# A change to a kernel

A Trainium2 kernel in raw Bass. Each change is traced through the code before it is run; then its result is given, and at the end why.

## The inputs

From the reference program:

~~~python
D_MODEL = 1024
BATCH = 1
SEQ = 256
DEPTH = 1
DEC_BATCH = 8
DEC_SEQ = 1
PAST_LEN = 2048
PAGE_SIZE = 128
HEAD_DIM = 64
ATT_HEADS = 8
ATT_W = ATT_HEADS * HEAD_DIM
MEM_HEADS = 4
MEM_W = MEM_HEADS * HEAD_DIM
CONV_W = D_MODEL // 4
MIX_W = ATT_W + CONV_W + MEM_W
PROJ_W = 3 * ATT_W + MEM_W + 3 * CONV_W
N_MEM = 256
CONV_K = 3
MOBA_BLOCK = 256
MOBA_TOPK = 3
Q_BLOCK = 128
N_EXPERTS = 32
TOP_K = 4
D_FF = D_MODEL
SWIGLU_LIMIT = 7.0
SWIGLU_ALPHA = 1.702
EXPERT_BLOCK = 128
LN_EPS = 1e-5
DN_ALPHA = (2 * DEPTH) ** 0.25
DN_BETA = (8 * DEPTH) ** -0.25
kernel_name = 'moba_shortconv_memxattn_moe_step'
~~~

The reference program's inputs, by name, type and shape:

~~~text
x_prompt: float32 [1, 256, 1024]
x_sample: float32 [8, 1, 1024]
cache_k: float32 [1, 160, 128, 8, 64]
cache_v: float32 [1, 160, 128, 8, 64]
cache_mem_k: float32 [1, 8, 256, 4, 64]
cache_mem_v: float32 [1, 8, 256, 4, 64]
state_conv: float32 [1, 8, 2, 256]
page_table: int32 [8, 16]
mem_prompt: float32 [1, 256, 1024]
w_in: float32 [1, 1024, 2560]
w_mem_kv: float32 [1, 1024, 512]
w_conv: float32 [1, 3, 256]
g_mix: float32 [1, 1024]
w_out: float32 [1, 1024, 1024]
ln1_g: float32 [1, 1024]
ln1_b: float32 [1, 1024]
w_router: float32 [1, 1024, 32]
b_router: float32 [1, 32]
w_gate_up: float32 [1, 32, 1024, 2048]
b_gate_up: float32 [1, 32, 2048]
w_down: float32 [1, 32, 1024, 1024]
b_down: float32 [1, 32, 1024]
ln2_g: float32 [1, 1024]
ln2_b: float32 [1, 1024]
~~~

## The kernel

This version passes the check below. Parts that the changes do not touch are left out, as marked.

~~~python
from contextlib import ExitStack
import concourse.bass as bass
from concourse import mybir
ALU = mybir.AluOpType
ACT = mybir.ActivationFunctionType
AX = mybir.AxisListType
F32 = mybir.dt.float32
BF16 = mybir.dt.bfloat16
I32 = mybir.dt.int32
U32 = mybir.dt.uint32
BIG = 1.0e30
PARTS = 128
class Counter:
    def __init__(self, sem):
        self.sem, self.n = sem, 0
# ... lines 16 to 19 left out
def layer_kernel(nc, x_prompt, x_sample, cache_k, cache_v, cache_mem_k, cache_mem_v, state_conv, page_table,
# ... lines 21 to 24 left out
    D = x_prompt.shape[2]
    NP = x_prompt.shape[1]
    NS = x_sample.shape[0]
    T = NP + NS
    KC = D // PARTS
    HD = 64
    HEADS = cache_k.shape[3]
    MHEADS = cache_mem_k.shape[3]
    AW = HEADS * HD
    MW = MHEADS * HD
    NMEM = mem_prompt.shape[1]
    PAGES = page_table.shape[1]
# ... lines 37 to 41 left out
    E = w_router.shape[2]
    FF = w_down.shape[2]
    TOPK = 4
    SLOTS = 32
    PAIR = 2 * SLOTS
    GROUPS = PARTS // SLOTS
    MAX_BLOCKS = E + (T * TOPK) // (SLOTS + 1)
    ENTRIES = MAX_BLOCKS + 2
    STEPS = 1 + T // SLOTS
    HALF = D // 2
    QUARTER = D // 4
    DK = FF // (2 * PARTS)
    QSCALE = HD ** -0.5
    ALPHA = 2.0 ** 0.25
    EPS = 1e-5
    LIMIT = 7.0
# ... lines 58 to 64 left out
    with ctx:
        def sb(name, shape, dt=F32):
            return ctx.enter_context(nc.sbuf_tensor(name, shape, dt))
        def sem(name):
            return ctx.enter_context(nc.semaphore(name))
# ... lines 70 to 74 left out
        x_cols = sb("x_cols", [PARTS, KC, T])
        work = sb("work", [PARTS, 2 * KC * NMEM])
        consts = sb("consts", [PARTS, CONSTS])
        small = sb("small", [PARTS, SMALLS])
        page_of = sb("page_of", [PARTS, NS], I32)
        page_row = sb("page_row", [PARTS, 2 * NS], I32)
        topi = sb("topi", [PARTS, 3, 8], U32)
        seli = sb("seli", [ROWS, 8], U32)
        rowi = sb("rowi", [PARTS, 9], I32)
# ... lines 84 to 90 stand in the diff
            a = used["c"]
            used["c"] += n
            assert used["c"] <= CONSTS
            return consts[0:rows, a:a + n]
        def scratch(n, rows=PARTS):
# ... lines 96 to 100 left out
        RA, RB = ring
# ... lines 102 to 142 left out
        expert_sum = RA[:, 2 * FF + D:2 * FF + D + KC * T].rearrange("p (j t) -> p j t", j=KC)
        ln2_gain, ln2_bias = RA[:, 6 * D:7 * D], RA[:, 7 * D:8 * D]
        rb = {"n": 0}
        def part_b(n, rows=PARTS):
            a = rb["n"]
            rb["n"] += n
            assert rb["n"] <= PAGES * AW
            return RB[0:rows, a:a + n]
        xg = part_b(HALF)
# ... lines 152 to 168 stand in the diff
        ones = const(PARTS)
        tri = const(PARTS)
        ones_b, tri_b = const(PARTS // 2).bitcast(BF16), const(PARTS // 2).bitcast(BF16)
        dist = const(3 * PARTS)
        eps = const(1)
        thresholds = const(STEPS)
        last_hot = const(1, 3 * E).bitcast(BF16)[:, 0:1]
# ... lines 176 to 215 left out
        ln_s = scratch(3 * 8).rearrange("p (c i) -> p c i", c=3)
# ... lines 217 to 220 left out
        w4 = scratch(3 * TOPK).rearrange("p (c k) -> p c k", c=3)
        w4s = scratch(3)
        chosen = part_b(3 * E // 2).bitcast(BF16).rearrange("p (c e) -> p c e", c=3)
        iota32 = scratch(E)
        nb = scratch(E)
        ends = scratch(E)
        starts = scratch(E)
        slots_g = part_b(3 * E).rearrange("p (c e) -> p c e", c=3)
        slot4 = scratch(3 * TOPK).rearrange("p (c k) -> p c k", c=3)
# ... lines 230 to 236 left out
        bias_hot = [work[0:3 * E, 5 * AW + 100 + i:5 * AW + 101 + i].bitcast(BF16)[:, 0:1] for i in range(2)]
        block_iota = work[0:1, 5 * AW + 300:5 * AW + 300 + ENTRIES]
        block_ef = work[0:1, 5 * AW + 400:5 * AW + 400 + ENTRIES]
# ... lines 240 to 244 left out
        sum_ready, sum_added = sem("token_columns_ready"), sem("token_columns_added")
        sums_zeroed, moe_ready, pieces_ready = sem("sums_zeroed"), sem("moe_rows_ready"), sem("bias_pieces")
        left_ready, weighted, weight_ready = sem("bias_left"), sem("slots_weighted"), sem("slot_weights")
        weight_summed = sem("slot_weights_summed")
        weight_turned, weight_copied = sem("slot_weights_turned"), sem("slot_weights_copied")
# ... lines 250 to 273 left out
        xgt_copied, gu_used = sem("gathered_turned_copied"), sem("gate_up_tiles_used")
        g_ready, sg_ready, hd_ready = sem("gate_clamped"), sem("sigmoid"), sem("hidden")
        hdt_ready, hdt_copied, gu_read = sem("hidden_turned"), sem("hidden_turned_copied"), sem("gate_up_read")
        dn_used, dn_copied, step_a = sem("down_tiles_used"), sem("down_copied"), sem("slot_equal")
        step_b, step_c, step_d = sem("slot_id_next"), sem("block_id_next"), sem("block_at_start")
        up_ready, bias_hot_ready, table_iota = sem("up_times_gate"), sem("bias_row_hot"), sem("block_numbers")
# ... lines 280 to 285 stand in the diff
        ring_in = [[sem("ring_a_low_in"), sem("ring_a_high_in")], [sem("ring_b_low_in"), sem("ring_b_high_in")]]
        gu_in = [sem(f"gate_up_in{k}") for k in range(KC)]
        dn_in = [sem(f"down_in{k}") for k in range(DK)]
        dve_n, pool_n = Counter(sem("dve_step")), Counter(sem("pool_step"))
        tiles = ([("small", i) for i in range(3)] + [("xt", k) for k in range(KC)] + [("proj", CQ + j) for j in range(4)] +
                 [("qs", 0)] + [("proj", CC + j) for j in range(4)] + [("mt", k) for k in range(KC)] +
# ... lines 292 to 300 left out
        TURN_FROM, TURN_PAGES = 5, 2
# ... lines 302 to 307 left out
        K_HALF = [1, 1] + [b % 2 for b in range(2, NS)]
# ... lines 309 to 326 left out
        def _(sp):
            sp.dma_start(x_rows[:, 0:2, :], x_prompt[0].rearrange("(c p) d -> p c d", p=PARTS)).then_inc(x_in, 16)
            sp.dma_start(x_rows[0:NS, 2, :], x_sample[:, 0, :]).then_inc(x_in, 16)
            with nc.allow_non_contiguous_dma(reason="page numbers, one a partition"):
                for b in range(NS):
                    sp.dma_start(page_of[:, b:b + 1],
                                 page_table[b].unsqueeze(1).broadcast_to([PAGES, PARTS // PAGES])).then_inc(pages_in, 16)
# ... lines 334 to 348 left out
            sp.dma_start(ln1_gain, ln1_g[0][None, :].broadcast_to([PARTS, D])).then_inc(ln1_in, 16)
            sp.dma_start(ln1_bias, ln1_b[0][None, :].broadcast_to([PARTS, D])).then_inc(ln1_in, 16)
# ... lines 351 to 360 left out
            sp.dma_start(ln2_gain, ln2_g[0][None, :].broadcast_to([PARTS, D])).then_inc(ln2_in, 16)
            sp.dma_start(ln2_bias, ln2_b[0][None, :].broadcast_to([PARTS, D])).then_inc(ln2_in, 16)
# ... lines 363 to 381 left out
            with sp.Fori(1, E) as e:
                last = sp.value_load(last_block[0:1, bass.ds(e - 1, 1)], min_val=0, max_val=MAX_BLOCKS - 1)
                for k in range(KC):
                    sp.wait_ge(gu_used, last * KC + (k + 1))
                    sp.dma_start(gate_up_w[:, k, :],
                                 gu_k[bass.ds(e, 1), :, k, :].rearrange("a p n -> (a p) n")).then_inc(gu_in[k], 16)
                for k in range(DK):
                    sp.wait_ge(dn_used, last * DK + (k + 1))
# ... lines 390 to 399 left out
        def _(pe):
# ... lines 401 to 621 left out
            for b in range(NS):
                out = bank[6 + b % 2]
                cols = slice(32 * (b // 4), 32 * (b // 4) + 32)
# ... lines 625 to 637 left out
                pe.matmul(out[0:32, :], po_new[:, cols], v_new, start=False, stop=True).then_inc(pv_done, 1)
# ... lines 639 to 671 left out
            for half in range(2):
                pe.wait_ge(parts_copied, half + 1)
# ... lines 674 to 695 left out
            pe.matmul(counts, ones_b[0:NS, :], c2, start=False, stop=True).then_inc(cnt_ready, 1)
            pe.wait_ge(rp_ready, 1)
            for a, row in enumerate((starts, ends)):
# ... lines 699 to 705 stand in the diff
                    rows = PARTS if c < 2 else NS
                    for half in range(2):
                        last = pe.matmul(p_gather[half * PAIR:(half + 1) * PAIR, :], slot_hot[0:rows, c, :],
                                         x_rows[0:rows, c, half * HALF:(half + 1) * HALF], start=(c == 0), stop=(c == 2))
                last.then_inc(gat_ready, 1)
# ... lines 711 to 739 stand in the diff
                pe.wait_ge(hd_ready, n + 1)
                for r in range(2):
# ... lines 742 to 827 stand in the diff
            act.dma_start(stage[0:KC, 0:PARTS], g_mix[0].rearrange("(j p) -> j p", p=PARTS)).then_inc(smalls_in, 16)
            act.dma_start(stage[0:3, 256:512], w_conv[0]).then_inc(smalls_in, 16)
            act.dma_start(stage[0:2 * NS, 512:768], state_conv[0].rearrange("b r c -> (b r) c")).then_inc(smalls_in, 16)
            for i, (kind, n) in enumerate(tiles):
# ... lines 832 to 834 left out
                if kind == "small":
                    dst, src = ((g_cols, src[:, 0:KC]), (w_cols, src[:, 0:6].rearrange("p (j i) -> p j i", j=2)),
# ... lines 837 to 853 left out
                act.activation(dst, src, ACT.Copy, scale=scale).then_inc(tile_copied, 1)
# ... lines 855 to 863 left out
            for i in range(NU + 2):
# ... lines 865 to 872 left out
                if 1 <= i <= NU:
# ... lines 874 to 879 left out
                    act.activation(probs_t, bank[2][:, :], ACT.Copy).then_inc(pt_copied, 1)
                if 2 <= i:
# ... lines 882 to 885 left out
                    act.activation(o_cols[p:p + HD, (OMEM if mem else OATT) + h // 2, 0:NP],
                                   bank[4][p:p + HD, (n % 2) * NP:(n % 2 + 1) * NP], ACT.Copy).then_inc(o_copied, 1)
                for m in pages_beside(i):
# ... lines 889 to 891 left out
                    act.activation(k_turned[m % 2][:, :], bank[(1, 5)[m % 2]][:, :], ACT.Copy).then_inc(page_copied, 1)
            act.wait_ge(page_scored, TURNED)
            wide = 2 * TURN_PAGES * HEADS
            for b in range(TURN_FROM, NS):
                src = bank[3][:, (b - TURN_FROM) * wide:(b - TURN_FROM + 1) * wide]
                dst = scores[:, :, b * HEADS:(b + 1) * HEADS].rearrange("p (c j) r -> p c j r", c=2)
                act.activation(dst[:, :, PAGES // 2 - TURN_PAGES:, :],
                               src.rearrange("p (c j r) -> p c j r", c=2, j=TURN_PAGES), ACT.Copy).then_inc(page_kept, 1)
            def layernorm_root(n, rows, c):
                act.wait_ge(res_ready, n)
                act.activation(ln_square(c)[0:rows], x_rows[0:rows, c, :], ACT.Square, bias=ln_s[0:rows, c, 2:3],
                               accum_out=ln_s[0:rows, c, 3:4]).then_inc(var_ready, 1)
# ... lines 904 to 914 left out
            act.activation(po_new, bank[5][0:NS, 320:320 + ROWS], ACT.Copy).then_inc(po_copied, 1)
# ... lines 916 to 918 left out
            act.activation(rms_p[:, 2, :], bank[5][:, 0:NP], ACT.Sqrt, bias=eps, scale=1.0 / MW).then_inc(rt_ready, 1)
# ... lines 920 to 927 left out
            for i in range(3):
# ... lines 929 to 932 left out
                act.activation(bias_down[0:rows], bias_left[0:rows, 2 * FF:2 * FF + D], ACT.Copy).then_inc(pieces_ready, 1)
            layernorm_root(1, PARTS, 0)
            layernorm_root(2, PARTS, 1)
            def x1_columns(c):
                for i in range(2):
                    act.wait_ge(x1t_ready, 2 * c + i + 1)
                    act.activation(o_cols[:, 4 * i:4 * i + 4, c * PARTS:(c + 1) * PARTS],
                                   bank[2 + i][:, :].rearrange("p (k t) -> p k t", k=4), ACT.Copy).then_inc(x1t_copied, 1)
            act.wait_ge(oc_ready, NS)
            act.activation(o_cols[:, OATT:OATT + 4, NP:T], bank[5][:, 320:320 + 4 * NS].rearrange("p (j b) -> p j b", j=4),
                           ACT.Copy).then_inc(oc_copied, 1)
            act.activation(o_cols[:, OMEM:OMEM + 2, NP:T], bank[5][:, 256:256 + 2 * NS].rearrange("p (j b) -> p j b", j=2),
                           ACT.Copy).then_inc(oc_copied, 1)
# ... lines 946 to 950 left out
            for half in range(2):
                act.wait_ge(parts_ready, half + 1)
                act.wait_ge(inverse_ready, 1)
                act.activation(sample_parts[:, half, :], bank[half][:, :], ACT.Copy, scale=rms_s).then_inc(parts_copied, 1)
# ... lines 955 to 957 left out
            act.activation(logit_parts, bank[0][:, 0:NP], ACT.Copy).then_inc(lgt_copied, 1)
            for i in range(2):
                act.wait_ge(x1t_ready, 5 + i)
                act.activation(o_cols[:, 4 * i:4 * i + 4, NP:T],
                               bank[2 + i][:, :].rearrange("p (k t) -> p k t", k=4)[:, :, 0:NS], ACT.Copy)\
                   .then_inc(x1t_copied, 1)
            act.wait_ge(xm_ready, 1)
            act.activation(w4, w4, ACT.Exp).then_inc(xe_ready, 1)
            act.wait_ge(rg_ready, 1)
            act.activation(expert_range, bank[7][0:3 * E, 0:2], ACT.Copy).then_inc(rg_copied, 1)
# ... lines 968 to 1015 stand in the diff
                act.activation(gate_up_w[0:rows, c, 0:D], x_rows[0:rows, c, :], ACT.Square, bias=ln_s[0:rows, c, 2:3],
                               accum_out=ln_s[0:rows, c, 3:4]).then_inc(fin_rt, 1)
                act.wait_ge(fin_rt, 2 * c + 1)
                act.activation(ln_s[0:rows, c, 4:5], ln_s[0:rows, c, 3:4], ACT.Sqrt, bias=eps[0:rows], scale=1.0 / D)\
                   .then_inc(fin_rt, 1)
        @block.gpsimd
        def _(pool):
            def step(instruction):
                pool.wait_ge(pool_n.sem, pool_n.on(instruction))
# ... lines 1025 to 1047 left out
            iota(slot_id, [[1, PAIR]]).then_inc(const_ready, 1)
# ... lines 1049 to 1052 left out
            def load_part(rows, b, half, part):
                width = PAGES * AW // 2
                pool.indirect_dma_start(ring[half][:, part * width:(part + 1) * width], None, rows,
                                        bass.IndirectOffsetOnAxis(ap=page_row[:, 2 * b + part:2 * b + part + 1], axis=0),
                                        bounds_check=2 * NPHYS * (PARTS // PAGES) - 1).then_inc(ring_in[half][part], 16)
# ... lines 1058 to 1095 left out
            pool.sem_inc(conv_done, 1)
            for j in range(2):
                cols = slice(j * PARTS, (j + 1) * PARTS)
                with nc.allow_non_contiguous_dma(reason="two rows of the convolution state"):
                    pool.dma_start(conv_prompt[0, 0][:, cols].rearrange("r p -> p r"), u[:, j, NP - 2:NP]).then_inc(conv_stored, 16)
                    pool.dma_start(conv_sample[0, :, 1, cols].rearrange("b p -> p b"), u[:, j, NP:T]).then_inc(conv_stored, 16)
            def load_router():
                pool.wait_ge(pv_ready, NU)
                iota(block_iota, [[1, ENTRIES]]).then_inc(table_iota, 1)
                with nc.allow_non_contiguous_dma(reason="rows of 128 bytes"):
                    pool.dma_start(w_r, w_router[0].rearrange("(k p) e -> p k e", p=PARTS)).then_inc(router_in, 16)
                pool.dma_start(br_row, b_router[0][None, :].broadcast_to([PARTS, E])).then_inc(router_in, 16)
# ... lines 1108 to 1118 left out
        def _(dve):
            def step(instruction):
                dve.wait_ge(dve_n.sem, dve_n.on(instruction))
# ... lines 1122 to 1157 left out
            def score_keys(slot):
                b, part = slot // 2, slot % 2
                half, first = K_HALF[b], part * PAGES // 2
# ... lines 1161 to 1169 left out
                dve.tensor_reduce(scores[:, first:first + n, b * HEADS:(b + 1) * HEADS],
                                  r.rearrange("p (g h d) -> p g h d", g=n, h=HEADS), AX.X, ALU.add).then_inc(k_scored, 1)
# ... lines 1172 to 1194 left out
            dve.tensor_tensor(so_spread.rearrange("p (b h) -> p b h", b=NS), delta8.rearrange("p (b h) -> p b h", b=NS),
                              so.unsqueeze(1).broadcast_to([NS, NS, HEADS]), ALU.mult).then_inc(so_ready, 1)
            def layernorm_center(c, banks, order):
# ... lines 1198 to 1200 left out
                for half in range(2):
                    cols = slice(half * HALF, (half + 1) * HALF)
# ... lines 1203 to 1205 left out
                dve.sem_inc(res_ready, 1)
# ... lines 1207 to 1274 left out
            dve.tensor_reduce(mstat[:, 0:1], bank[4][0:MROWS, 0:NMEM], AX.X, ALU.max, negate=True).then_inc(mm_max, 1)
# ... lines 1276 to 1307 left out
            dve.tensor_tensor(sq_s, o_cols[:, :, T - 32:T], o_cols[:, :, T - 32:T], ALU.mult).then_inc(sq_ready, 1)
            dve.wait_ge(sq_ready, 2)
            dve.tensor_tensor(o_cols[:, :, NP:T], o_cols[:, :, NP:T], g_cols.unsqueeze(2).broadcast_to([PARTS, KC, NS]),
                              ALU.mult).then_inc(mix_ready, 1)
            dve.wait_ge(rt_ready, 2)
            dve.reciprocal(rms_s, rms_s).then_inc(inverse_ready, 1)
            dve.tensor_scalar(sum_logits, iota32, row_f[:, 7:8], None, ALU.is_equal).then_inc(lgt_ones, 1)
# ... lines 1315 to 1322 stand in the diff
            pl = bank[4][:, 0:3 * E].rearrange("p (c e) -> p c e", c=3)
            dve.wait_ge(lg_ready, 1)
            step(dve.tensor_tensor(lg[:, 0:2, :], pl[:, 0:2, :], br_row.unsqueeze(1).broadcast_to([PARTS, 2, E]), ALU.add))
            dve.sem_inc(prompt_logits_read, 1)
# ... lines 1327 to 1337 left out
            with nc.allow_low_precision(reason="zeros and ones"):
                dve.tensor_reduce(chosen, onehot.rearrange("p c k e -> p c e k"), AX.X, ALU.add).then_inc(ch_ready, 1)
# ... lines 1340 to 1346 left out
            dve.sem_inc(rp_ready, 1)
# ... lines 1348 to 1353 left out
            step(dve.tensor_tensor(oh_g, onehot, slots_g.unsqueeze(2).broadcast_to([PARTS, 3, TOPK, E]), ALU.mult))
            step(dve.tensor_reduce(slot4, oh_g, AX.X, ALU.add))
            def slots(n):
                if not isinstance(n, int) or n > 0:
                    dve.wait_ge(gat_ready, n)
                    dve.wait_ge(step_b, n)
                    dve.wait_ge(weight_ready, n)
                dve.tensor_tensor(slot_eq, slot_id.unsqueeze(1).unsqueeze(1).broadcast_to([PARTS, 3, TOPK, PAIR]),
                                  slot4.unsqueeze(3).broadcast_to([PARTS, 3, TOPK, PAIR]), ALU.is_equal).then_inc(step_a, 1)
# ... lines 1363 to 1368 stand in the diff
                   .then_inc(weighted, 1)
# ... lines 1370 to 1387 stand in the diff
                dve.wait_ge(step_d, n + 1)
                dve.scalar_tensor_tensor(bias_hot[side], block_id, expert_range[:, 1:2], block_ge, ALU.is_lt, ALU.mult)\
# ... lines 1390 to 1401 stand in the diff
                dve.tensor_tensor(hid, up_v, sig_v, ALU.mult).then_inc(hd_ready, 1)
            slots(0)
            step(dve.memset(block_id, 0.0))
            bi = ENTRIES
            dve.wait_ge(table_iota, 1)
            step(dve.tensor_tensor(ends_cmp, block_iota.unsqueeze(2).broadcast_to([1, bi, E]),
                                   ends[0:1].unsqueeze(1).broadcast_to([1, bi, E]), ALU.is_ge))
            step(dve.tensor_reduce(block_ef, ends_cmp, AX.X, ALU.add))
            step(dve.tensor_scalar(block_ef, block_ef, float(E - 1), None, ALU.min))
            step(dve.tensor_copy(block_expert[:, :], block_ef))
# ... lines 1412 to 1417 stand in the diff
            step(dve.reciprocal(w4s, w4s))
            step(dve.tensor_tensor(w4, w4, w4s.unsqueeze(2).broadcast_to([PARTS, 3, TOPK]), ALU.mult))
            dve.wait_ge(rg_copied, 1)
            dve.sem_inc(step_c, 1)
            bias_rows(0, 0)
            slot_weights(0)
# ... lines 1424 to 1460 stand in the diff
                dve.scalar_tensor_tensor(gate_up_w[0:rows, c, D:2 * D], x, s[:, 2:3], ln2_gain[0:rows], ALU.add, ALU.mult)\
                   .then_inc(gained, 1)
            for c in range(3):
                rows = PARTS if c < 2 else NS
                x, s = x_rows[0:rows, c, :], ln_s[0:rows, c]
# ... lines 1466 to 1492 left out
~~~

## The check

Each version is built for the chip and then run in the instruction-level simulator with its race detector on. The run must end, and the outputs must be finite and agree with the reference within bounds. A version can fail by a data race, a semaphore race, a deadlock, NaN or inf, wrong values, a read of memory that it has not written, or a refusal by the build. The simulator fills memory that was never written with NaN and refuses most reads of bytes that still belong to an earlier tile. The race detector takes semaphore waits and drains, with what follows from them, as order. Queue order serves between TensorE's matmuls and transposes, except in the row-tile case below; on another engine it does not order a compute instruction's write after an earlier compute instruction's read, whatever the distance. It also counts as data races, when nothing orders them, two engines on one PSUM bank and 32-partition quadrant, reads included; two matmuls from different row tiles of one tiling mode into one bank and quadrant; and two Pool instructions in which different Q7 cores both read or both write the same 16 partitions, the cores being counted from each operand's start partition. A wait on an engine's compute instruction covers its earlier compute instructions. Most reads of SBUF or PSUM bytes last written under another tensor's name are refused, padding included.

## Change 1, to the kernel above

~~~diff
--- before.py
+++ after.py
@@ -84,7 +84,7 @@
         k_turned_b = sb("k_turned_b", [PARTS, AW])
         block_expert = sb("block_expert", [1, ENTRIES], I32)
         last_block = sb("last_block", [1, E], I32)
-        n_blocks = sb("n_blocks", [1, 2], I32)
+        n_blocks = sb("n_blocks", [1, 3], I32)
         bank = [ctx.enter_context(nc.psum_tensor(f"bank{i}", [PARTS, 512], F32))[:, :] for i in range(8)]
         used = {"c": 0, "s": 0}
         def const(n, rows=PARTS):
@@ -152,17 +152,22 @@
         xg_t = part_b(HALF).rearrange("p (j h s) -> p j h s", j=4, h=2)
         gate_v, up_v, sig_v, hid = part_b(QUARTER), part_b(QUARTER), part_b(QUARTER), part_b(QUARTER)
         hid_t = part_b(2 * PARTS).rearrange("p (r g s) -> p r g s", r=2, g=GROUPS)
-        out_rows = part_b(HALF)
+        pair_rows = part_b(2 * HALF).rearrange("p (h n) -> p h n", h=2)
         slot_eq = part_b(3 * TOPK * PAIR).rearrange("p (c k s) -> p c k s", c=3, k=TOPK)
         slot_hot = part_b(3 * PAIR).rearrange("p (c s) -> p c s", c=3)
         onehot = part_b(3 * TOPK * E).rearrange("p (c k e) -> p c k e", c=3, k=TOPK)
         slot_weight = part_b(3 * PAIR).rearrange("p (c s) -> p c s", c=3)
-        slot_weight_wide = part_b(3 * 2 * PARTS).rearrange("p (c h g s) -> p c h g s", c=3, h=2, g=GROUPS)
-        slot_weight_t = part_b(3 * PARTS)
+        slot_weight_wide = RA[:, 1664:1664 + 3 * 2 * PARTS].rearrange("p (c h g s) -> p c h g s", c=3, h=2, g=GROUPS)
+        slot_weight_t = part_b(2 * T).rearrange("p (h t) -> p h t", h=2)
+        final_weight_wide = RA[:, 0:3 * 2 * PARTS].rearrange("p (c h g s) -> p c h g s", c=3, h=2, g=GROUPS)
+        final_eq = RA[:, 768:768 + 3 * TOPK * PAIR].rearrange("p (c k s) -> p c k s", c=3, k=TOPK)
+        final_id, final_base = RA[:, 1536:1536 + PAIR], RA[:, 1600:1602]
+        count_odd = RA[:, 1602:1603].bitcast(I32)
         table_room = part_b(ENTRIES * E)
         ends_cmp = table_room[0:1].rearrange("p (b e) -> p b e", e=E)
         oh_g = table_room[:, E * STEPS:E * STEPS + 3 * TOPK * E].rearrange("p (c k e) -> p c k e", c=3, k=TOPK)
         nb_cmp = table_room[:, 0:E * STEPS].rearrange("p (e m) -> p e m", m=STEPS)
+        final = ((bank[6], bank[7]), (bank[0], bank[4]), (bank[2], bank[3]))
         down_tiles = down_flat.rearrange("p (k n) -> p k n", k=DK)
         down_rows = down_flat.rearrange("p (k r n) -> p k r n", k=DK, r=2)
         ident = const(PARTS)
@@ -280,6 +285,8 @@
         rows_stored, conv_stored, y_ready = sem("key_value_rows_stored"), sem("conv_stored"), sem("y_ready")
         out_done, fin_sq, fin_rt = sem("outputs_stored"), sem("final_squares"), sem("final_root")
         gained, page_turned, page_copied = sem("final_rows_gained"), sem("page_turned"), sem("page_copied")
+        final_weight_ready, final_weight_turned = sem("final_weights"), sem("final_weights_turned")
+        final_weight_copied, final_rows_copied = sem("final_weights_copied"), sem("final_rows_copied")
         page_scored, page_kept, q_cols_ready = sem("page_scored"), sem("page_scores_kept"), sem("query_columns")
         lgt_ready, lgt_copied, lgt_ones = sem("logit_parts"), sem("logit_parts_copied"), sem("logit_selector")
         inverse_ready, prompt_logits_read = sem("sample_rms_inverse"), sem("prompt_logits_read")
@@ -699,7 +706,7 @@
                 for r in range(3):
                     last = pe.matmul(bank[7][r * E:(r + 1) * E, a:a + 1], row, ident[:, 0:1], start=True, stop=True)
             last.then_inc(rg_ready, 1)
-            p_gu, p_down, p_gather, p_hid_t, p_x_t, p_w_t = bank[0:6]
+            p_gu, p_down, p_gather, p_hid_t, p_w_t = (bank[0], bank[4]), bank[1], bank[2], bank[3], bank[5]
             def gather(n):
                 pe.wait_ge(hot_ready, n + 1)
                 for c in range(3):
@@ -711,29 +718,29 @@
             def turn_gathered(n):
                 pe.wait_ge(gat_copied, n + 1)
                 for j in range(4):
-                    last = pe.transpose(p_x_t[:, j * PARTS:(j + 1) * PARTS], xg[:, j * PARTS:(j + 1) * PARTS], ident[:, :])
+                    last = pe.transpose(p_gather[:, j * PARTS:(j + 1) * PARTS], xg[:, j * PARTS:(j + 1) * PARTS], ident[:, :])
                 last.then_inc(xgt_ready, 1)
             def gate_up_bias(i, side):
                 pe.wait_ge(bias_hot_ready, i + 1)
                 for g in range(GROUPS):
-                    pe.matmul(p_gu[g * SLOTS:(g + 1) * SLOTS, :], bias_hot[side].broadcast_to([3 * E, SLOTS]),
+                    pe.matmul(p_gu[side][g * SLOTS:(g + 1) * SLOTS, :], bias_hot[side].broadcast_to([3 * E, SLOTS]),
                               bias_up.rearrange("p (s n) -> p s n", s=2)[:, :, g * QUARTER:(g + 1) * QUARTER],
                               start=True, stop=False)
             def gate_up_tile(e, side, k):
                 pe.wait_ge(gu_in[k], e * 16 + 16)
                 for g in range(GROUPS):
-                    last = pe.matmul(p_gu[g * SLOTS:(g + 1) * SLOTS, :],
+                    last = pe.matmul(p_gu[side][g * SLOTS:(g + 1) * SLOTS, :],
                                      xg_t[:, k % 4, k // 4, side * SLOTS:(side + 1) * SLOTS],
                                      gate_up_w[:, k, :].rearrange("p (s n) -> p s n", s=2)[:, :, g * QUARTER:(g + 1) * QUARTER],
                                      start=False, stop=(k == KC - 1))
                 last.then_inc(gu_used, 1)
-            def turn_weights(i, pair, side):
+            def turn_weights(pair, h):
                 pe.wait_ge(weight_ready, pair + 1)
-                pe.wait_ge(weight_copied, i + 1)
+                pe.wait_ge(weight_copied, 2 * pair + (h + 1))
                 for c in range(3):
                     rows = PARTS if c < 2 else NS
                     last = pe.transpose(p_w_t[:, c * PARTS:c * PARTS + rows],
-                                        slot_weight_wide[0:rows, c, side].rearrange("p g s -> p (g s)"),
+                                        slot_weight_wide[0:rows, c, h].rearrange("p g s -> p (g s)"),
                                         ident[0:rows, 0:rows])
                 last.then_inc(weight_turned, 1)
             def turn_hidden(n):
@@ -742,86 +749,102 @@
                     last = pe.transpose(p_hid_t[:, r * PARTS:(r + 1) * PARTS],
                                         hid.rearrange("p (c r) -> p r c", r=2)[:, r, :], ident[:, :])
                 last.then_inc(hdt_ready, 1)
-            def down(n, hot, e):
+            def down(n, side, hot, e):
                 pe.wait_ge(hdt_copied, n + 1)
-                pe.wait_ge(dn_copied, n + 1)
+                pe.wait_ge(dn_copied, 2 * n + 2)
+                places = (0, PAIR) if side == 0 else (PAIR, 0)
                 for h in range(2):
-                    last = pe.matmul(p_down[h * PAIR:h * PAIR + SLOTS, :], hot.broadcast_to([3 * E, SLOTS]),
+                    last = pe.matmul(p_down[places[h]:places[h] + SLOTS, :], hot.broadcast_to([3 * E, SLOTS]),
                                      bias_down[:, h * HALF:(h + 1) * HALF], start=True, stop=False)
                 last.then_inc(hot_used, 1)
                 for k in range(DK):
                     pe.wait_ge(dn_in[k], e * 16 + 16)
                     for h in range(2):
                         for r in range(2):
-                            at_row = h * PAIR + r * SLOTS
+                            at_row = places[h] + r * SLOTS
                             last = pe.matmul(p_down[at_row:at_row + SLOTS, :], hid_t[:, r, k, :],
                                              down_rows[:, k, r, h * HALF:(h + 1) * HALF],
                                              start=(k == 0 and r == 1), stop=(k == DK - 1))
                     last.then_inc(dn_used, 1)
-            def add_pair(m, t):
-                pe.wait_ge(sum_added, 8 * m + (2 * t + 2))
-                for h in range(2):
-                    parts = slice(h * PAIR, (h + 1) * PAIR)
-                    last = pe.matmul(bank[6 + h][:, 0:T], out_rows[parts, t * PARTS:(t + 1) * PARTS],
-                                     slot_weight_t[parts, 0:T], start=True, stop=True)
-                last.then_inc(sum_ready, 1)
+            def add_pair(pair, d, u):
+                h, t = u // 4, u % 4
+                if u == 0:
+                    pe.wait_ge(weight_copied, 2 * pair + 4)
+                if t == 0:
+                    pe.wait_ge(dn_copied, 2 * d + (3 + h))
+                pe.wait_ge(sum_added, 8 * pair + (u + 7))
+                pe.matmul(bank[6 + u % 2][:, 0:T], pair_rows[:, h, t * PARTS:(t + 1) * PARTS], slot_weight_t[:, h, :],
+                          start=True, stop=True).then_inc(sum_ready, 1)
             gather(0)
             turn_gathered(0)
             pe.wait_ge(table_ready, 1)
             pe.wait_ge(pieces_ready, 3)
             count = pe.value_load(n_blocks[0:1, 0:1], min_val=E, max_val=MAX_BLOCKS)
             last_no = pe.value_load(n_blocks[0:1, 1:2], min_val=E - 1, max_val=MAX_BLOCKS - 1)
+            sums_made = pe.value_load(n_blocks[0:1, 2:3], min_val=4 * E - 8, max_val=4 * MAX_BLOCKS)
             pe.wait_ge(xgt_copied, 1)
             gate_up_bias(0, 0)
             for k in range(KC):
                 gate_up_tile(0, 0, k)
-            turn_weights(0, 0, 0)
+            pe.wait_ge(sums_zeroed, 1)
+            turn_weights(0, 0)
             with pe.Fori(0, MAX_BLOCKS // 2) as q:
                 for side in (1, 0):
                     i, d = q * 2 + (2 - side), q * 2 + (1 - side)
                     with pe.If(i < count):
                         e_down = pe.value_load(block_expert[0:1, bass.ds(d, 1)], min_val=0, max_val=E - 1)
                         e_up = pe.value_load(block_expert[0:1, bass.ds(i, 1)], min_val=0, max_val=E - 1)
-                        pair = q + (1 - side)
-                        pe.wait_ge(xgt_copied, pair + 1)
+                        pe.wait_ge(xgt_copied, i + 1)
                         pe.wait_ge(gu_read, i)
                         gate_up_bias(i, side)
                         for k in range(KC):
                             gate_up_tile(e_up, side, k)
-                            if k == 0:
-                                pe.wait_ge(dn_copied, i)
-                                pe.wait_ge(weight_copied, i)
-                            if k < 4:
-                                add_pair(d, k)
-                            if k == 1:
+                            if k == 2:
                                 turn_hidden(d)
-                            if k == 3:
-                                down(d, bias_hot[1 - side], e_down)
-                            if k == 5 and side == 1:
-                                gather(q + 1)
+                            elif k == 3:
+                                down(d, 1 - side, bias_hot[1 - side], e_down)
+                            if side == 1:
+                                if k == 4:
+                                    gather(q + 1)
+                                elif k == 5:
+                                    turn_gathered(q + 1)
+                            elif k >= 4:
+                                add_pair(q, d, 2 * (k - 4))
+                                add_pair(q, d, 2 * (k - 4) + 1)
                         if side == 1:
-                            turn_gathered(q + 1)
-                        turn_weights(i, pair, side)
+                            turn_weights(q, 1)
+                        else:
+                            turn_weights(q + 1, 0)
                     with pe.Else():
                         pass
             turn_hidden(last_no)
-            pe.wait_ge(dn_copied, count)
-            pe.wait_ge(weight_copied, count)
-            for t in range(4):
-                add_pair(last_no, t)
-            down(last_no, last_hot, E - 1)
-            pe.wait_ge(dn_copied, count + 1)
-            pe.wait_ge(weight_copied, count + 1)
-            for t in range(4):
-                add_pair(count, t)
+            pe.wait_ge(weight_copied, last_no + 2)
+            pe.wait_ge(final_weight_ready, 1)
+            for h in range(2):
+                if h:
+                    pe.wait_ge(final_weight_copied, 1)
+                for c in range(3):
+                    rows = PARTS if c < 2 else NS
+                    last = pe.transpose(p_w_t[:, c * PARTS:c * PARTS + rows],
+                                        final_weight_wide[0:rows, c, h].rearrange("p g s -> p (g s)"), ident[0:rows, 0:rows])
+                last.then_inc(final_weight_turned, 1)
+            pe.wait_ge(sum_added, sums_made + 8)
+            pe.wait_ge(hdt_copied, last_no + 1)
             for c in range(3):
                 rows = PARTS if c < 2 else NS
-                for t in range(4):
+                for h in range(2):
+                    for t in range(4):
+                        pe.matmul(final[c][h][0:rows, t * PARTS:(t + 1) * PARTS],
+                                  expert_sum[:, 4 * h + t, c * PARTS:c * PARTS + rows], ident[:, :], start=True, stop=False)
+            down(last_no, 1, last_hot, E - 1)
+            pe.wait_ge(final_weight_copied, 2)
+            for c in range(3):
+                rows = PARTS if c < 2 else NS
+                for h in range(2):
                     if c == 0:
-                        pe.wait_ge(sum_added, count * 8 + (2 * t + 4))
-                    for h in range(2):
-                        last = pe.transpose(bank[2 * c + h][0:rows, t * PARTS:(t + 1) * PARTS],
-                                            expert_sum[:, 4 * h + t, c * PARTS:c * PARTS + rows], ident[:, :])
+                        pe.wait_ge(final_rows_copied, h + 1)
+                    last = pe.matmul(final[c][h][0:rows, :], slot_weight_t[:, h, c * PARTS:c * PARTS + rows],
+                                     pair_rows[:, h, :], start=False, stop=True)
                 last.then_inc(moe_ready, 1)
         @block.scalar
         def _(act):
@@ -968,48 +991,59 @@
             def copy_gathered(n):
                 act.wait_ge(gat_ready, n)
                 act.activation(xg, bank[2][:, :], ACT.Copy).then_inc(gat_copied, 1)
-            def copy_turned(n):
+            def copy_turned(n, side):
                 act.wait_ge(xgt_ready, n)
-                act.activation(xg_t.rearrange("p j h s -> p (j h s)"), bank[4][:, :], ACT.Copy).then_inc(xgt_copied, 1)
-            def copy_weights(n):
-                act.wait_ge(sum_ready, 4 * n + 4)
-                act.wait_ge(weight_turned, n + 1)
-                act.activation(slot_weight_t[:, 0:T], bank[5][:, 0:T], ACT.Copy).then_inc(weight_copied, 1)
+                act.activation(xg_t.rearrange("p j h s -> p (j h) s")[:, :, side * SLOTS:(side + 1) * SLOTS],
+                               bank[2][:, :].rearrange("p (j s) -> p j s", j=KC)[:, :, side * SLOTS:(side + 1) * SLOTS],
+                               ACT.Copy).then_inc(xgt_copied, 1)
+            def copy_weights(n, h):
+                act.wait_ge(weight_turned, n)
+                act.activation(slot_weight_t[:, h, :], bank[5][:, 0:T], ACT.Copy).then_inc(weight_copied, 1)
             def copy_hidden(n):
                 act.wait_ge(hdt_ready, n + 1)
                 act.activation(hid_t.rearrange("p r g s -> p (r g s)"), bank[3][:, 0:2 * PARTS], ACT.Copy).then_inc(hdt_copied, 1)
-            def copy_down(n):
+            def copy_down(n, side):
                 act.wait_ge(dn_used, n * DK + DK)
-                act.activation(out_rows, bank[1][:, :], ACT.Copy).then_inc(dn_copied, 1)
+                for h in range(2):
+                    at_row = PAIR * (h if side == 0 else 1 - h)
+                    act.activation(pair_rows[at_row:at_row + PAIR, h, :], bank[1][at_row:at_row + PAIR, :], ACT.Copy)\
+                       .then_inc(dn_copied, 1)
             def sigmoid(n):
                 act.wait_ge(g_ready, n + 1)
                 act.activation(sig_v, gate_v, ACT.Sigmoid, scale=SW_ALPHA).then_inc(sg_ready, 1)
             copy_gathered(1)
-            copy_turned(1)
+            copy_turned(1, 0)
+            copy_turned(1, 1)
             act.wait_ge(table_ready, 1)
             count = act.value_load(n_blocks[0:1, 0:1], min_val=E, max_val=MAX_BLOCKS)
             last_no = act.value_load(n_blocks[0:1, 1:2], min_val=E - 1, max_val=MAX_BLOCKS - 1)
             act.wait_ge(sums_zeroed, 1)
-            act.sem_inc(dn_copied, 1)
-            act.sem_inc(weight_copied, 1)
+            act.sem_inc(dn_copied, 2)
+            act.sem_inc(weight_copied, 2)
             sigmoid(0)
+            copy_weights(1, 0)
             with act.Fori(0, MAX_BLOCKS // 2) as q:
                 for side in (1, 0):
                     i, d = q * 2 + (2 - side), q * 2 + (1 - side)
                     with act.If(i < count):
                         copy_hidden(d)
-                        copy_weights(d)
-                        copy_down(d)
+                        copy_down(d, 1 - side)
                         if side == 1:
                             copy_gathered(q + 2)
+                            copy_turned(q + 2, 0)
                         sigmoid(i)
+                        copy_weights(i + 1, side)
                         if side == 1:
-                            copy_turned(q + 2)
+                            copy_turned(q + 2, 1)
                     with act.Else():
                         pass
             copy_hidden(last_no)
-            copy_weights(last_no)
-            copy_down(last_no)
+            for h in range(2):
+                act.wait_ge(final_weight_turned, h + 1)
+                act.activation(slot_weight_t[:, h, :], bank[5][:, 0:T], ACT.Copy).then_inc(final_weight_copied, 1)
+            act.activation(ln_s[:, 0, 4:5], eps, ACT.Sqrt)
+            act.wait_ge(dn_used, last_no * DK + DK)
+            act.activation(pair_rows[0:PAIR, 1, :], bank[1][0:PAIR, :], ACT.Copy).then_inc(final_rows_copied, 1)
             for c in range(3):
                 rows = PARTS if c < 2 else NS
                 act.wait_ge(fin_sq, c + 1)
@@ -1315,8 +1349,7 @@
             dve.wait_ge(pv_done, NS)
             dve.wait_ge(unit_read, 2 * NS)
             step(dve.memset(expert_sum.rearrange("p j t -> p (j t)"), 0.0))
-            step(dve.memset(slot_weight_t, 0.0))
-            dve.memset(out_rows, 0.0).then_inc(sums_zeroed, 1)
+            dve.memset(pair_rows, 0.0).then_inc(sums_zeroed, 1)
             layernorm_center(2, bank[6:8], 3)
             layernorm_scale(2, 3)
             dve.wait_ge(router_in, 32)
@@ -1363,6 +1396,13 @@
                 dve.wait_ge(step_a, n + 1)
                 dve.tensor_scalar(slot_id, slot_id, float(PAIR), None, ALU.add).then_inc(step_b, 1)
                 dve.tensor_reduce(slot_hot, slot_eq.rearrange("p c k s -> p c s k"), AX.X, ALU.add).then_inc(hot_ready, 1)
+            def widen(wide):
+                for h in range(2):
+                    sides = slot_weight.rearrange("p c (a s) -> p c a s", a=2)
+                    for g in range(2):
+                        last = dve.tensor_copy(wide[:, :, h, 2 * g:2 * g + 2, :],
+                                               sides[:, :, g ^ h, :].unsqueeze(2).broadcast_to([PARTS, 3, 2, SLOTS]))
+                return last
             def slot_weights(n):
                 dve.wait_ge(hot_ready, n + 1)
                 dve.tensor_tensor(slot_eq, slot_eq, w4.unsqueeze(3).broadcast_to([PARTS, 3, TOPK, PAIR]), ALU.mult)\
@@ -1370,18 +1410,29 @@
                 dve.wait_ge(weighted, n + 1)
                 dve.tensor_reduce(slot_weight, slot_eq.rearrange("p c k s -> p c s k"), AX.X, ALU.add).then_inc(weight_summed, 1)
                 dve.wait_ge(weight_summed, n + 1)
-                for c in range(3):
-                    last = dve.tensor_copy(slot_weight_wide[:, c],
-                                           slot_weight[:, c].rearrange("p (h s) -> p h s", h=2).unsqueeze(2)
-                                           .broadcast_to([PARTS, 2, GROUPS, SLOTS]))
-                last.then_inc(weight_ready, 1)
-            def add_pair(m, t):
-                dve.wait_ge(sum_ready, 4 * m + (t + 1))
-                dve.wait_ge(sum_added, 8 * m + (2 * t + 2))
-                for h in range(2):
-                    j = 4 * h + t
-                    dve.tensor_tensor(expert_sum[:, j, :], expert_sum[:, j, :], bank[6 + h][:, 0:T], ALU.add)\
-                       .then_inc(sum_added, 1)
+                widen(slot_weight_wide).then_inc(weight_ready, 1)
+            def final_weights():
+                step(dve.tensor_copy(count_odd, ends[:, E - 1:E]))
+                step(dve.tensor_scalar(count_odd, count_odd, 1, None, ALU.bitwise_and))
+                step(dve.tensor_copy(final_base[:, 0:1], count_odd))
+                step(dve.tensor_scalar(final_base[:, 0:1], final_base[:, 0:1], -2.0 * SLOTS * ENTRIES, -2.0 * SLOTS,
+                                       ALU.mult, ALU.add))
+                step(dve.tensor_scalar(final_base[:, 1:2], ends[:, E - 1:E], float(SLOTS), None, ALU.mult))
+                for a in range(2):
+                    ids = final_id[:, a * SLOTS:(a + 1) * SLOTS]
+                    step(dve.tensor_scalar(ids, iota32, final_base[:, 1:2], final_base[:, 0:1] if a == 0 else -float(SLOTS),
+                                           ALU.add, ALU.add))
+                step(dve.tensor_tensor(final_eq, final_id.unsqueeze(1).unsqueeze(1).broadcast_to([PARTS, 3, TOPK, PAIR]),
+                                       slot4.unsqueeze(3).broadcast_to([PARTS, 3, TOPK, PAIR]), ALU.is_equal))
+                step(dve.tensor_tensor(final_eq, final_eq, w4.unsqueeze(3).broadcast_to([PARTS, 3, TOPK, PAIR]), ALU.mult))
+                dve.wait_ge(weight_ready, 1)
+                step(dve.tensor_reduce(slot_weight, final_eq.rearrange("p c k s -> p c s k"), AX.X, ALU.add))
+                widen(final_weight_wide).then_inc(final_weight_ready, 1)
+            def add_pair(pair, u):
+                dve.wait_ge(sum_ready, 8 * pair + (u + 1))
+                dve.wait_ge(sum_added, 8 * pair + (u + 1))
+                dve.tensor_tensor(expert_sum[:, u, :], expert_sum[:, u, :], bank[6 + u % 2][:, 0:T], ALU.add)\
+                   .then_inc(sum_added, 1)
             def bias_rows(n, side):
                 dve.wait_ge(step_c, n + 1)
                 dve.tensor_scalar(block_ge, block_id, expert_range[:, 0:1], None, ALU.is_ge).then_inc(step_d, 1)
@@ -1390,12 +1441,13 @@
                    .then_inc(bias_hot_ready, 1)
                 dve.wait_ge(bias_hot_ready, n + 1)
                 dve.tensor_scalar(block_id, block_id, 1.0, None, ALU.add).then_inc(step_c, 1)
-            def hidden(n):
+            def hidden(n, side):
                 dve.wait_ge(gu_used, n * KC + KC)
-                dve.tensor_scalar(gate_v, bank[0][:, 0:QUARTER], LIMIT, None, ALU.min).then_inc(g_ready, 1)
-                dve.tensor_scalar(up_v, bank[0][:, QUARTER:HALF], -LIMIT, LIMIT, ALU.max, ALU.min).then_inc(gu_read, 1)
+                gu = bank[4 * side]
+                dve.tensor_scalar(gate_v, gu[:, 0:QUARTER], LIMIT, None, ALU.min).then_inc(g_ready, 1)
+                dve.tensor_scalar(up_v, gu[:, QUARTER:HALF], -LIMIT, LIMIT, ALU.max, ALU.min).then_inc(gu_read, 1)
                 dve.wait_ge(g_ready, n + 1)
-                dve.wait_ge(gu_read, n + 1)
+                dve.wait_ge(gu_read, n + 2)
                 dve.scalar_tensor_tensor(up_v, up_v, 1.0, gate_v, ALU.add, ALU.mult).then_inc(up_ready, 1)
                 dve.wait_ge(up_ready, n + 1)
                 dve.wait_ge(sg_ready, n + 1)
@@ -1412,6 +1464,8 @@
             step(dve.tensor_scalar(block_ef[:, 0:E], ends[0:1], -1.0, None, ALU.add))
             step(dve.tensor_copy(last_block[:, :], block_ef[:, 0:E]))
             step(dve.tensor_copy(n_blocks[:, 0:1], ends[0:1, E - 1:E]))
+            step(dve.tensor_copy(n_blocks[:, 2:3], block_ef[:, E - 1:E]))
+            step(dve.tensor_scalar(n_blocks[:, 2:3], n_blocks[:, 2:3], 1, 3, ALU.logical_shift_right, ALU.logical_shift_left))
             dve.tensor_copy(n_blocks[:, 1:2], block_ef[:, E - 1:E]).then_inc(table_ready, 1)
             dve.wait_ge(xe_ready, 1)
             step(dve.tensor_reduce(w4s, w4, AX.X, ALU.add))
@@ -1424,37 +1478,39 @@
             bias_rows(1, 1)
             slots(1)
             dve.wait_ge(sums_zeroed, 1)
-            dve.sem_inc(sum_added, 2)
+            dve.sem_inc(sum_added, 8)
+            dve.sem_inc(gu_read, 1)
             dve.wait_ge(table_ready, 1)
             count = dve.value_load(n_blocks[0:1, 0:1], min_val=E, max_val=MAX_BLOCKS)
             last_no = dve.value_load(n_blocks[0:1, 1:2], min_val=E - 1, max_val=MAX_BLOCKS - 1)
-            hidden(0)
+            final_weights()
+            hidden(0, 0)
             with dve.Fori(0, MAX_BLOCKS // 2) as q:
                 for side in (1, 0):
-                    i, d = q * 2 + (2 - side), q * 2 + (1 - side)
+                    i = q * 2 + (2 - side)
                     with dve.If(i < count):
-                        for t in range(4):
-                            add_pair(d, t)
                         if side == 0:
                             dve.wait_ge(weight_turned, i)
                             slot_weights(q + 1)
                             slots(q + 2)
-                        hidden(i)
                         dve.wait_ge(hot_used, i)
                         bias_rows(i + 1, 1 - side)
+                        if side == 0:
+                            for u in range(8):
+                                add_pair(q, u)
+                        hidden(i, side)
                     with dve.Else():
                         pass
             dve.wait_ge(ln2_in, 32)
-            for n in (last_no, count):
-                for t in range(4):
-                    add_pair(n, t)
+            dve.wait_ge(dn_used, last_no * DK + DK)
+            dve.tensor_copy(pair_rows[PAIR:PARTS, 0, :], bank[1][PAIR:PARTS, :]).then_inc(final_rows_copied, 1)
             for c in range(3):
                 rows = PARTS if c < 2 else NS
                 x, s = x_rows[0:rows, c, :], ln_s[0:rows, c]
                 dve.wait_ge(moe_ready, c + 1)
                 for half in range(2):
                     cols = slice(half * HALF, (half + 1) * HALF)
-                    step(dve.scalar_tensor_tensor(x[:, cols], x[:, cols], ALPHA, bank[2 * c + half][0:rows, :], ALU.mult,
+                    step(dve.scalar_tensor_tensor(x[:, cols], x[:, cols], ALPHA, final[c][half][0:rows, :], ALU.mult,
                                                   ALU.add, accum_out=s[:, half:half + 1]))
                 step(dve.tensor_scalar(s[:, 2:3], s[:, 0:1], s[:, 1:2], -1.0 / D, ALU.add, ALU.mult))
                 dve.sem_inc(fin_sq, 1)
~~~

### Trace

1. Hunks, in the diff's order.
 - `n_blocks` grows to 3 words.
 - `pair_rows` (1024 words, RB) replaces `out_rows`. `slot_weight_t` becomes [128, 2, 264]. `slot_weight_wide`, `final_weight_wide`, `final_eq`, `final_id`, `final_base` and `count_odd` are placed in RA[0:2432]. `final` names banks 6,7 / 0,4 / 2,3.
 - Four new semaphores.
 - PE: `p_gu` alternates banks 0 and 4, `turn_gathered` goes to bank 2, weights turn per half, `down` places halves by side, `add_pair` runs once a pair.
 - PE tail: new final weights, and an accumulation into `final`.
 - ACT: `copy_turned` by side, `copy_weights` by half, `copy_down` in two pieces, new tail.
 - DVE: `pair_rows` memset, `widen`, `final_weights`, `add_pair`, `hidden(n, side)`, the third `n_blocks` word, new loop order and tail.

2. Sizes. T = 264, MAX_BLOCKS = 32 + 1056//33 = 64, ENTRIES = 66. RB loses 768 + 384 + 512 words and gains 528 + 1024, so it shrinks by 112. In RA, 768 + 768 = 1536, id to 1600, base to 1602, odd to 1603, wide 1664 to 2432, below `expert_sum` at 3072. What else lies in RA[0:3072] is left out. If it is `bias_left`, ACT reads it before the `Exp` that gives `xe_ready`, which DVE awaits before `slot_weights(0)`.

3. Gate/up banks. `sem_inc(gu_read, 1)` gives 1 and `hidden(n)` gives n+2. PE at i = 1 waits 1 and writes bank 4. At i = 2 it waits 2, so `hidden(0)` has read bank 0. At i = 63 it waits 63, which is `hidden(61)`, also bank 4. `hidden` waits `n + 2`, its own increment. Closed.

4. Gathering. `copy_turned(1,0)` and `(1,1)` make `xgt_copied` 2; PE waits i+1. At q = 0, side 1, the wait for 2 comes before `gather(1)` overwrites bank 2. `turn_gathered(1)` waits `gat_copied` 2, so ACT has left the bank. Could `copy_turned(2, 1)` overwrite columns that tiles k = 6 and 7 of block 1 still read? It follows `sigmoid(1)`, which needs `g_ready` 2, after `gu_used` 16. Closed. The side-0 half was last read by block 0, before that turn.

5. Weight copies. The initial value is 2 and copies follow. `turn_weights(0, 1)` waits only 2; does bank 5 still have its reader, `copy_weights(1, 0)`? In that trip `down(0)` waited `hdt_copied` 1, an ACT instruction after that copy, so it is covered. For `turn_weights(1, 0)`, `down(1)` waits `hdt_copied` 2, after `copy_weights(2, 1)`. Overwriting `slot_weight_t[:, 0]` needs `weight_turned` 3, after all eight `add_pair` matmuls. Closed.

6. Down and sums. `down(1)` waits `dn_copied` 4 = 2 + two pieces of block 0. `add_pair(0, 1, 0)` waits 5, then 6 at u = 4. `sum_added` starts at 8: u = 2 waits 9, DVE's add of u = 0, the same bank. Pair 1 u = 0 waits 15, the add of u = 6. DVE's own wait 8·pair+u+1 is the previous write of that column. The placements of `down`, `copy_down` and `widen` agree: side 0 at (0, 64), side 1 at (64, 0), and `g ^ h` selects the same.

7. Third word. With count 32: (31>>1)<<3 = 120 = 4E−8; with 64: 31·8 = 248, below 256. The pairs added are those with 2q+2 < count, 15 and 31. It matches `sums_made + 8`. For an odd count, group 0 ids become 32·count − 64 − 4224 + s, all negative, so the stale block gets weight 0.

8. DVE order. `slot_weights(1)` overwrites `slot_weight` read by the final `widen`; its wait on `weighted` 2, a later DVE increment, covers that. `slot_weight_wide` is rewritten after `weight_turned` reaches i, both turns. `bias_rows(i + 1, 1 - side)` waits `hot_used` i, met by `down(i-1)` within block i's tiles, so moving it ahead of `hidden(i)` makes no cycle.

9. Tail copies. ACT writes `pair_rows[0:PAIR, 1, :]` and DVE writes `pair_rows[PAIR:PARTS, 0, :]`. Both wait on `dn_used, last_no * DK + DK`, and both do `.then_inc(final_rows_copied, 1)`. They read different quadrants of bank 1, so there is no bank conflict. PE does `pe.wait_ge(final_rows_copied, h + 1)`: at h = 0 it waits for 1, then reads `pair_rows[:, 0, :]`, which needs DVE's rows. Does something make DVE's increment the first? Neither engine waits on the other after `dn_used`. ACT's increment can satisfy the 1, and PE then reads rows 64–127 of half 0 while DVE may still be writing them. Value 2 at h = 1 is sound, but value 1 can be met by either increment. This is a semaphore race, with a data race behind it.

10. Tail accumulation. For each `final[c][h]` four matmuls, t = 0..3, each have `start=True, stop=False` on 128 columns of one bank, then one matmul over 512 columns has `start=False`. The Trainium skill's PSUM page says a starting matmul clears the written bits of the whole 2 KiB bank on the quadrants written. After t = 3 only columns 384–511 keep the bit; the last matmul overwrites columns 0–383 and drops `expert_sum` there. Is another instruction restoring the bits? None stands between them except `down`, in bank 1. So on a chip the values would also be wrong, on every schedule.

11. Other tail accesses. Banks 6 and 7 are free after `sum_added` at `sums_made + 8`; banks 0 and 4 after `hdt_copied`, whose hidden stage followed the reads; bank 3's last reader is `copy_hidden(last_no)`, awaited; bank 2's last `copy_turned` precedes it on ACT. Bank 5 waits `final_weight_copied` 1 between halves. Closed.

12. Weighing. Two faults stand: the wait for 1 on `final_rows_copied`, which two unordered engines raise, and the cleared bits in `final`. Both are independent of timing: the detector judges the wait by order rather than luck, and the bits are cleared on every schedule. The ambiguous wait is met during the run. The forecast is a semaphore race, with wrong values behind it.

Verdict before the run: it fails with a semaphore race (chance of passing: 3 in 100).

### Result

The version failed with a data race.

~~~text
PsumBankConflict: PSUM bank conflict (core 0): PE WRITE(bank5) and the earlier Activation READ(bank5) both use PSUM bank 5, partitions 0-31, and nothing orders them: the earlier instruction is Activation instruction #493 and engine PE is only synchronized with Activation instructions through #492.
Prior Instruction I-2298 : ACT Activation wait:S[slot_weights_turned]>=R[Activation_tmp_2293] out=[dt.float32@ring_b_set+4864:[[8192, 128], [1, 264]]] in=[dt.float32@bank5_set:[[512, 128], [1, 264]], 0, 1, 0] func=ActivationFunctionType.Copy  update:S[slot_weights_copied]++1
Current Instruction I-1809 :  PE Matmult wait:S[final_weights]>=1 out=[dt.float32@bank5_set:[[512, 128], [1, 128]]] in=[dt.float32@consts_set:[[1330, 128], [1, 128]], dt.float32@ring_a_set:[[8192, 128], [1, 128]]] start_tensor_calc=True stop_tensor_calc=True is_transpose=True tile_size=(128, 128) tile_position=(0, 0) 
~~~

## Trying a fix

PE's first final transpose (I-1809) writes bank 5 while ACT's `copy_weights` (I-2298, #493) may read it; PE knows ACT only through #492. `weight_copied` starts at 2, `copy_weights(1, 0)` makes 3, and trip i makes i + 3. After trip `last_no` it is `last_no + 3`, yet the changed tail waits for `last_no + 2`. Inside the loop `hdt_copied` covers such a gap; here `turn_hidden(last_no)` is awaited only later, so step 11 closed bank 5 too early. The repair must cover the last copy, which the wait itself can do. Two further tail faults hold, steps 9 and 10: `final_rows_copied` at 1 can be met by either engine, so with this one semaphore both copies must be counted, and four starts in one bank clear each other's bits, so only t = 0 may start.

~~~diff
--- before.py
+++ after.py
@@ -819,5 +819,5 @@
                         pass
             turn_hidden(last_no)
-            pe.wait_ge(weight_copied, last_no + 2)
+            pe.wait_ge(weight_copied, last_no + 3)
             pe.wait_ge(final_weight_ready, 1)
             for h in range(2):
@@ -836,5 +836,5 @@
                     for t in range(4):
                         pe.matmul(final[c][h][0:rows, t * PARTS:(t + 1) * PARTS],
-                                  expert_sum[:, 4 * h + t, c * PARTS:c * PARTS + rows], ident[:, :], start=True, stop=False)
+                                  expert_sum[:, 4 * h + t, c * PARTS:c * PARTS + rows], ident[:, :], start=(t == 0), stop=False)
             down(last_no, 1, last_hot, E - 1)
             pe.wait_ge(final_weight_copied, 2)
@@ -843,5 +843,5 @@
                 for h in range(2):
                     if c == 0:
-                        pe.wait_ge(final_rows_copied, h + 1)
+                        pe.wait_ge(final_rows_copied, 2)
                     last = pe.matmul(final[c][h][0:rows, :], slot_weight_t[:, h, c * PARTS:c * PARTS + rows],
                                      pair_rows[:, h, :], start=False, stop=True)
~~~

The last trip's `copy_weights` raises `weight_copied` to exactly `last_no + 3`, after PE's own `turn_weights`, so the wait is reachable and covers #493. Waiting for 2 counts both row copies, and neither needs anything PE does later. With one start per bank, t = 1 to 3 overwrite cleared columns and the closing matmul adds everywhere. The remaining risk is a further fault in the tail or in left-out lines; the counts recounted elsewhere close. Chance of passing: 84 in 100.

The patched version passed the check.

The pass confirms that the three edits together suffice; none was tested alone, and the patched version was not run on a chip. The patch cures the fault and keeps the change. Waiting for 2 at h = 0 also makes half 0's closing matmul wait for ACT's rows of half 1, which it does not read, so that overlap is given up. `turn_weights` keeps a wait one below its last copy, which `down` covers.

## Why change 1 failed

The rule is that another engine's write into a reused PSUM bank must be ordered after the last reader of that bank in the same 32-partition quadrant. Where a wait on that reader's semaphore is to give the order, it must reach the value that the reader gives, the initial `sem_inc` included. It follows from the check's rule that two engines on one bank and quadrant must be ordered. Before the change the tail waited for `weight_copied` at count + 1, exactly the last copy by the old start of 1, ahead of the final transposes into bank 5.

The last `sigmoid`, reached through `hd_ready` and `sg_ready`, stands on ACT before the last copy and so orders nothing after it.

A chip is exposed too: the Trainium skill's PSUM page says that a TensorE write overlapping a ScalarE read in one bank and quadrant raises `PSUM_COLLISION` and mostly gives wrong data (not run).

The trace in hindsight. Step 11 went wrong: "Bank 5 waits `final_weight_copied` 1 between halves. Closed." It checked the second half's write against the first half's copy, and left the first write unchecked against the loop's last copy. Step 5 had noted the start value of 2 and closed the loop's short wait through `hdt_copied`; the same test at the tail would have shown that wait standing after the transposes.

Step 12 therefore counted two faults where three stood, and ranked them wrongly: the bank 5 transposes precede the `final_rows_copied` wait in PE's order.

The faults named in steps 9 and 10 do follow from the code, though the run stopped before either. The patched version mends both, by the wait for 2 and by `start=(t == 0)`, and no run showed either fault by itself.

To carry over. When a PSUM bank is reused after a loop, count every increment including the initial `sem_inc`, and check that the wait before the first new write reaches the last reader's value, or that another wait before that write covers the reader. A wait that covered the same shortfall inside the loop may stand after the write in the tail.
